# A change to a kernel

A Trainium2 kernel in raw Bass. Each change is traced through the code before it is run; then its result is given, and at the end why.

## The inputs

From the reference program:

~~~python
D_MODEL = 2048
BATCH = 1
SEQ = 256
DEPTH = 2
DIFF_HEADS = 8
DIFF_QK_DIM = 64
DIFF_V_DIM = 128
DIFF_WIDTH = DIFF_HEADS * DIFF_V_DIM
MLA_HEADS = 8
MLA_Q_RANK = 512
MLA_KV_RANK = 512
MLA_NOPE_DIM = 128
MLA_ROPE_DIM = 64
MLA_V_DIM = 128
MLA_WIDTH = MLA_HEADS * MLA_V_DIM
MIX_WIDTH = DIFF_WIDTH + MLA_WIDTH
IN_SIZES = (
    DIFF_HEADS * 2 * DIFF_QK_DIM,
    DIFF_HEADS * 2 * DIFF_QK_DIM,
    DIFF_WIDTH,
    DIFF_WIDTH,
    MLA_Q_RANK,
    MLA_KV_RANK,
    MLA_ROPE_DIM,
    MLA_WIDTH,
)
IN_WIDTH = sum(IN_SIZES)
ROPE_THETA = 10000.0
NUM_BUCKETS = 32
MAX_DISTANCE = 128
BLOCK_Q = 128
EPS = 1e-6
NEG_INF = -1e30
DEPTH_2 = 1
SSM_HEAD_DIM = 64
SSM_HEADS = D_MODEL // SSM_HEAD_DIM
D_SSM = SSM_HEADS * SSM_HEAD_DIM
SSM_GROUPS = 8
HEADS_PER_GROUP = SSM_HEADS // SSM_GROUPS
D_STATE = 128
CONV_WIDTH = 4
SSD_CHUNK = 128
D_XBC = D_SSM + 2 * SSM_GROUPS * D_STATE
ATT_HEAD_DIM = 128
ATT_HEADS = D_MODEL // ATT_HEAD_DIM
D_ATT = ATT_HEADS * ATT_HEAD_DIM
def setup_inputs(seed=0):
    out = dict(first_inputs(seed))
    for name, value in second_inputs(seed + 1).items():
        if name != "x":
            out[name + "_2"] = value
    return out
def setup_inputs(seed=0):
    import zlib
    import numpy as np
    out = dict(_drawn_inputs(seed))
    spreads = {}
    factors = {'diff_subln_g': 5.012, 'mla_q_norm_g': 8.0, 'mla_kv_norm_g': 8.0, 'conv_b_2': 5.491}
    for name, (base, spread) in spreads.items():
        noise = np.random.default_rng([zlib.crc32(name.encode()), seed]).standard_normal(out[name].shape)
        drawn = base * np.exp(spread * noise) if base else spread * noise
        out[name] = __import__('jax').numpy.asarray(drawn.astype(out[name].dtype))
    for name, factor in factors.items():
        out[name] = (out[name] * factor).astype(out[name].dtype)
    return out
~~~

## The kernel

This version passes the check below. Parts that the changes do not touch are left out, as marked.

~~~python
import itertools
import math
from contextlib import ExitStack
import concourse.bass as bass
from concourse import mybir
F32 = mybir.dt.float32
F32R = mybir.dt.float32r
ALU = mybir.AluOpType
ACT = mybir.ActivationFunctionType
P = 128
D = 2048
S = 256
T = S // P
DEPTH = 2
UNIT = 512
KC = 2
CHUNK = KC * UNIT
RING = 4
KT = D // P
# ... lines 20 to 23 left out
MH, NOPE, ROPE, MV = 8, 128, 64, 128
# ... lines 25 to 28 left out
SH, SG, HPG, SN = 32, 8, 4, 128
# ... lines 30 to 35 left out
C_G, C_QG, C_KVG, C_SUB, C_LAM, C_INIT = 0, 16, 20, 24, 152, 408
C_N = 410
B_PRE, B_MLP, B_SSM, B_CW, B_CB, B_DTB, B_AL, B_DS = 0, 16, 32, 48, 176, 208, 240, 272
B_N = 304
ROWS = ((0, P, P), (P, 3 * P, 0))
def unit_order():
# ... lines 42 to 59 left out
    yield ("up", 0), UC
    for g in range(1, GROUPS):
        yield ("up", g), UC
        yield from ((("down", g - 1, i), GT // KC) for i in range(4))
    yield from ((("down", GROUPS - 1, i), GT // KC) for i in range(4))
UNITS = {}
N_CHUNKS = 0
# ... lines 67 to 75 stand in the diff
    for key, n in sizes:
        out[key] = at
        at += n
# ... lines 79 to 93 left out
def build(nc, x, layer_c, w_in, w_uq, w_ukv, w_out, rel_table, block_c, rows_c, w_in_2,
          w_out_2, w_up, w_down, c_ident, c_tri, c_mask, c_bucket, c_rope, out):
    with ExitStack() as ctx:
        def sb(name, shape, dt=F32):
            return ctx.enter_context(nc.sbuf_tensor(name, shape, dt))
        def sem(name):
            return ctx.enter_context(nc.semaphore(name))
        pe, act, dve, pool, sp = nc.tensor, nc.scalar, nc.vector, nc.gpsimd, nc.sync
# ... lines 102 to 109 stand in the diff
        ident = sb("ident", [P, P])
        tri = sb("tri", [P, P])
        ones = sb("ones", [P, P])
        masks = sb("masks", [P, 2, S])
        minus_half = sb("minus_half", [P, 1])
        lc = sb("lc", [P, C_N])
        bc = sb("bc", [P, B_N])
        rope = sb("rope", [P, T, 2, ROPE])
        ARENA = 21 * 1024
        arena = sb("arena", [P, ARENA])
        stat = sb("stat", [P, 128])
        def cut(at, *shape):
            n = math.prod(shape)
            assert at + n <= ARENA, (at, n)
            ap = arena[:, at:at + n]
            if len(shape) == 2:
                return ap.rearrange("p (a b) -> p a b", b=shape[1])
            if len(shape) == 3:
                return ap.rearrange("p (a b c) -> p a b c", b=shape[1], c=shape[2])
# ... lines 129 to 136 stand in the diff
            sem(n) for n in ("ld_x", "ld_table", "ld_const", "ld_layer", "ld_bias"))
        ld_gain, vec_out, stored = sem("ld_gain"), sem("vec_out"), sem("stored")
        rounded, split, used = sem("rounded"), sem("split"), sem("used")
        evac_a, evac_v = sem("evac_a"), sem("evac_v")
        turned, turned_hi, turned_lo = sem("turned"), sem("turned_hi"), sem("turned_lo")
        squares, meaned, powered, diagonal = (
            sem("squares"), sem("meaned"), sem("powered"), sem("diagonal"))
        act_step, dve_step = sem("act_step"), sem("dve_step")
        consts_set, bias_made, bias_act, bias_dve = (
            sem("consts_set"), sem("bias_made"), sem("bias_act"), sem("bias_dve"))
        lam_in, lam_exp = sem("lam_in"), sem("lam_exp")
        scored, maxed, exped, weighed, p_turned, p_copied, applied = (
            sem(n) for n in ("scored", "maxed", "exped", "weighed", "p_turned", "p_copied", "applied"))
        o_squared, finished, out_turned, moved_hi, moved_lo = (
            sem(n) for n in ("o_squared", "finished", "out_turned", "moved_hi", "moved_lo"))
        gate_a, gate_ready = sem("gate_a"), sem("gate_ready")
        kr_turned, kr_back, roped, rope_turned, rope_act, rope_dve = (
            sem(n) for n in ("kr_turned", "kr_back", "roped", "rope_turned", "rope_act", "rope_dve"))
        dt_turned, dt_step, dt_exp, dt_ready, dt_summed, dt_sums_out = (
            sem(n) for n in ("dt_turned", "dt_step", "dt_exp", "dt_ready", "dt_summed", "dt_sums_out"))
        xs_turned, xs_copied, z_gate = sem("xs_turned"), sem("xs_copied"), sem("z_gate")
        cb_made, rows_made, decayed, scan_exp, masked, scan_x, scan_y, y_made = (
# ... lines 159 to 165 stand in the diff
        vec = cut(1024, DH, 512)
        bias = cut(19456, DH, S)
        diags = cut(18176, 4, P)
# ... lines 169 to 172 left out
        kr = cut(13 * 1024 + 256, T, ROPE)
        krd = cut(13 * 1024 + 512, T, 2 * ROPE)
        kr_f = cut(13 * 1024 + 768, S)
# ... lines 176 to 187 left out
        qkT2 = cut(4 * 1024, 32, S)
# ... lines 189 to 191 left out
        dt_f = cut(16896, S)
# ... lines 193 to 196 left out
        dA = cut(A + 4 * n2, T, SH)
        acs = cut(A + 5 * n2, 3, SH)
        aneg = cut(A + 7 * n2, SH)
        xbc = cut(4 * 1024, 32, S)
# ... lines 201 to 203 left out
        dec = cut(G + 1024, HPG, 3 * P)
        xdt = cut(G + 2560, T, HPG, HD)
        yb = cut(G + 3072, T, HPG * HD)
# ... lines 207 to 213 stand in the diff
        ss2 = stat[:, 8:10]
        r1, r_keep, r2 = stat[:, 40:42], stat[:, 42:44], stat[:, 44:46]
        def head_stats(e, maps):
# ... lines 217 to 223 left out
        size, landed_at, slot_sum = [CHUNK] * N_CHUNKS, [0] * N_CHUNKS, [0] * RING
        for key, (_, c0, n) in UNITS.items():
# ... lines 226 to 230 left out
        def sp_program():
# ... lines 232 to 234 left out
            def slot_free(c):
                if c >= RING:
                    sp.wait_ge(split, c - RING + 1)
            def load(c, src, n, k):
                slot_free(c)
                dst = raw[:, c % RING, 0:k * n].rearrange("p (k n) -> p k n", k=k)
                sp.dma_start(dst, src.rearrange("(k p) n -> p k n", p=P)).then_inc(landed[c % RING], 32)
            def unit(key, w, col):
                _, c0, n = UNITS[key]
                for j in range(n):
                    load(c0 + j, w[j * KC * P:(j + 1) * KC * P, col:col + UNIT], UNIT, KC)
            def low_rank(key, w, c_at, c_n, h0, hn):
                _, c0, n = UNITS[key]
                for j in range(n):
                    s = (c0 + j) % RING
                    slot_free(c0 + j)
                    for k in range(KC):
                        dst = raw[:, s, k * UNIT:(k + 1) * UNIT].rearrange("p (h c) -> p h c", h=hn)
                        r0 = (j * KC + k) * P
                        sp.dma_start(dst, w[r0:r0 + P, h0:h0 + hn, c_at:c_at + c_n]).then_inc(landed[s], 16)
            for l in range(DEPTH):
# ... lines 256 to 260 left out
                c0 = UNITS["kr", l][1]
# ... lines 262 to 294 left out
            def down(g):
                for i in range(4):
                    unit(("down", g, i), w_down[g * UNIT:(g + 1) * UNIT, :], i * UNIT)
            unit(("up", 0), w_up, 0)
            for g in range(1, GROUPS):
                unit(("up", g), w_up, g * UNIT)
                down(g - 1)
            down(GROUPS - 1)
# ... lines 303 to 315 stand in the diff
                    for kk in range(KC):
                        k = j * KC + kk
# ... lines 318 to 324 stand in the diff
                            pe.matmul(o, wh, al, start=False, stop=False, skip_group_check=True)
# ... lines 326 to 334 stand in the diff
                    for kk in range(KC):
                        k = j * KC + kk
                        wh, wl = w_hi[:, s, kk * UNIT:(kk + 1) * UNIT], w_lo[:, s, kk * UNIT:(kk + 1) * UNIT]
# ... lines 338 to 359 stand in the diff
                    ins.then_inc(used, 1)
            def turn(phase, kp, src, bank, before, scaled=True):
# ... lines 362 to 364 left out
                for kk in range(2):
                    for t in range(T):
                        k = 2 * kp + kk
                        o = pa[:, bank, kk * S + t * P:kk * S + (t + 1) * P]
# ... lines 369 to 409 left out
            for l in range(DEPTH):
# ... lines 411 to 426 left out
                pe.wait_ge(evac_a, OUT_A["kr", l])
                pe.wait_ge(evac_v, OUT_V["kr", l])
# ... lines 429 to 465 left out
                def latent_hook(j):
                    if j == 0:
                        pe.wait_ge(evac_v, OUT_V["kr", l])
# ... lines 469 to 503 left out
                pe.wait_ge(evac_a, OUT_A["vb", l, 1])
                pe.wait_ge(evac_v, OUT_V["vb", l, 1])
# ... lines 506 to 534 left out
                row_unit(("o_mla", l, 0), a_hi, a_lo, 8, o_mla_hook)
                for i in range(1, 4):
                    row_unit(("o_mla", l, i), a_hi, a_lo, 8)
# ... lines 538 to 542 left out
            have_turned("pre", 0)
            def pre_hook(j):
                if j + 3 < UC:
# ... lines 546 to 554 stand in the diff
            pe.wait_ge(evac_v, OUT_V["v2", 3])
            def dil_score(h):
                g = head_no("dil", 0, h)
                pe.wait_ge(maxed, g)
                q, k = qkT2[:, h, :], qkT2[:, AH + h, :]
                pe.matmul(pa[:, 0, 0:P], q[:, 0:P], k[:, 0:P], start=True, stop=True)
                pe.matmul(pa[:, 0, P:3 * P], q[:, P:S], k[:, 0:S], start=True, stop=True).then_inc(scored, 1)
            def dil_slot(slot):
                for h, (score_at, turn_at, apply_at) in enumerate(DIL_AT):
# ... lines 564 to 574 left out
            pe.wait_ge(evac_v, OUT_V["dt",])
# ... lines 576 to 580 left out
            def turn_x(i):
                b = i % 2
                pe.wait_ge(evac_a, OUT_A["conv", i // 2])
# ... lines 584 to 613 left out
            def scan_score(g):
                b_g, c_g = xbc[:, 16 + g, :], xbc[:, 24 + g, :]
                if g == 0:
                    pe.wait_ge(evac_a, OUT_A["conv", 7])
# ... lines 618 to 661 left out
            for i in range(1, 4):
                row_unit(("o_ssm", i), a_hi, a_lo)
# ... lines 664 to 667 left out
            def mlp_hook(j):
# ... lines 669 to 671 left out
                    have_turned("mlp", j + 1)
            def down(g):
                b = g % 2
# ... lines 675 to 683 stand in the diff
            n_step = 0
            def step(ins):
                nonlocal n_step
                n_step += 1
                ins.then_inc(act_step, 1)
                act.wait_ge(act_step, n_step)
            def no_hook(j):
                pass
            def round_chunk(c):
                if c >= N_CHUNKS:
                    return
                s = c % RING
                act.wait_ge(landed[s], landed_at[c])
                if c >= RING:
# ... lines 698 to 721 stand in the diff
                if gain is None:
                    act.copy(a_hi[:, a0 + 2 * kp:a0 + 2 * kp + 2, :],
                             pa[:, bank, :].rearrange("p (k s) -> p k s", k=2)).then_inc(turned_hi, 1)
                    return
                for kk in range(2):
                    k = 2 * kp + kk
                    ins = act.activation(a_hi[:, a0 + k, :], pa[:, bank, kk * S:(kk + 1) * S], ACT.Copy,
                                         scale=gain[:, k:k + 1])
                ins.then_inc(turned_hi, 1)
            def square(dst, src, total):
                return act.activation(dst, src, ACT.Square, accum_out=total)
            def exp_step(g, e, maps, scores):
                _, neg, den, _ = head_stats(e, maps)
# ... lines 735 to 741 left out
            def p_copy(g):
# ... lines 743 to 745 left out
                act.copy(pt_s, pa[:, 2, 0:3 * P]).then_inc(p_copied, 1)
            def move_hi(g, ot, dst):
                act.wait_ge(out_turned, g + 1)
                act.copy(dst, ot).then_inc(moved_hi, 1)
            diff_ot, mla_ot, tail_ot = pa[:, 3, S:2 * S], pa[:, 1, 0:S], pa[:, 2, 0:S]
            for dst, src in ((bucket[0:33, :], c_bucket), (table[0:32, :], rel_table)):
                act.dma_start(dst, src).then_inc(ld_table, 16)
            for dst, src in ((tri[:, :], c_tri), (masks[:, :, :], c_mask), (bc[:, :], block_c),
                             (rope[:, :, :, :], c_rope)):
                act.dma_start(dst, src).then_inc(ld_const, 16)
            for h in range(0, DH, 2):
                act.wait_ge(bias_made, h + 1)
                act.copy(vec[:, h, :], pa[:, h % 4, :]).then_inc(bias_act, 1)
# ... lines 759 to 765 left out
            for l in range(DEPTH):
# ... lines 767 to 782 left out
                act.wait_ge(evac_v, OUT_V["va_za", l, 3])
                act.wait_ge(evac_a, OUT_A["va_za", l, 3])
# ... lines 785 to 810 left out
                act.wait_ge(evac_a, OUT_A["c", l, 1])
# ... lines 812 to 818 left out
                def latent_hook(j):
                    if j == 0:
                        act.wait_ge(kr_turned, l + 1)
                        act.copy(kr, pa[:, 3, 0:T * ROPE].rearrange("p (t c) -> p t c", t=T)).then_inc(kr_back, 1)
# ... lines 823 to 829 left out
                def rope_out():
                    act.wait_ge(rope_turned, l + 1)
                    act.copy(qrT[:, 0:2, :], pa[:, 0, :].rearrange("p (a s) -> p a s", a=2))
                    act.copy(krT, pa[:, 2, 0:S]).then_inc(rope_act, 1)
# ... lines 834 to 838 left out
                act.wait_ge(evac_v, OUT_V["zb", l, 1])
                act.wait_ge(evac_a, OUT_A["zb", l, 1])
# ... lines 841 to 856 left out
                for i in range(4):
                    unit(("o_mla", l, i), none_out, lambda j: mla_slot(16 + j) if i == 0 else None, late=i == 3)
                    c = slice(i * UNIT, (i + 1) * UNIT)
                    act.wait_ge(evac_v, OUT_V["o_mla", l, i])
# ... lines 861 to 868 left out
            pre_col = bc[:, B_PRE:B_PRE + KT]
            for kp in range(3):
                turn_hi("pre", kp, kp % 2, pre_col)
            def pre_hook(j):
# ... lines 873 to 879 stand in the diff
                for h, (score_at, turn_at, apply_at) in enumerate(DIL_AT):
                    g = head_no("dil", 0, h)
# ... lines 882 to 887 left out
            unit(("dt",), none_out, late=True)
            act.wait_ge(dt_step, 3)
            act.activation(aneg, bc[:, B_AL:B_AL + SH], ACT.Exp)
            act.activation(v1, v1, ACT.Exp).then_inc(dt_exp, 1)
            act.wait_ge(evac_a, OUT_A["z2", 3])
            act.wait_ge(evac_v, OUT_V["z2", 3])
# ... lines 894 to 896 left out
            def conv_slot(slot):
                if slot % 2 == 0 and 2 <= slot <= 16:
                    i = (slot - 2) // 2
                    act.wait_ge(xs_turned, i + 1)
                    act.copy(xs[:, :, 2 * P * i:2 * P * (i + 1)],
                             pa[:, i % 2, :].rearrange("p (t c) -> p t c", t=T)).then_inc(xs_copied, 1)
                if slot >= 24:
# ... lines 904 to 910 stand in the diff
                unit(("conv", i), silu_out, lambda j: conv_slot(UC * (i - 4) + j) if i >= 4 else None)
            def scan_slot(slot):
                for g, (score_at, apply_at) in enumerate(SCAN_AT):
                    if slot == apply_at:
                        act.wait_ge(y_gated, g + 1)
                        for t in range(T):
                            ins = square(ysq, yb[:, t, :], stat[:, 28 + t:29 + t])
                            if t == 0:
                                step(ins)
# ... lines 920 to 932 left out
            for i in range(4):
                unit(("o_ssm", i), none_out, ssm_hook if i == 0 else no_hook, late=i == 3)
                c = slice(i * UNIT, (i + 1) * UNIT)
                act.wait_ge(evac_v, OUT_V["o_ssm", i])
# ... lines 937 to 943 left out
            mlp_col = bc[:, B_MLP:B_MLP + KT]
            for kp in range(4):
                turn_hi("mlp", kp, kp, mlp_col)
            def mlp_hook(j):
                if j + 4 < UC:
# ... lines 949 to 968 stand in the diff
                    unit(("down", g, i), none_out)
            up(0)
            for g in range(1, GROUPS):
                up(g)
                down(g - 1)
            down(GROUPS - 1)
            act.wait_ge(evac_v, OUT_V["down", GROUPS - 1, 3])
# ... lines 976 to 981 left out
        def dve_program():
            n_step = n_mean = 0
            def step(ins):
                nonlocal n_step
                n_step += 1
                ins.then_inc(dve_step, 1)
                dve.wait_ge(dve_step, n_step)
            def no_hook(j):
                pass
            def split_chunk(c):
                if c >= N_CHUNKS:
                    return
                s = c % RING
                dve.wait_ge(rounded, c + 1)
# ... lines 996 to 1023 stand in the diff
                if gain is None:
                    hi = a_hi[:, a0 + 2 * kp:a0 + 2 * kp + 2, :]
                    dve.tensor_tensor(a_lo[:, a0 + 2 * kp:a0 + 2 * kp + 2, :],
                                      pa[:, bank, :].rearrange("p (k s) -> p k s", k=2), hi.bitcast(F32),
                                      ALU.subtract).then_inc(turned_lo, 1)
                    return
                for kk in range(2):
                    k = 2 * kp + kk
                    ins = dve.scalar_tensor_tensor(a_lo[:, a0 + k, :], pa[:, bank, kk * S:(kk + 1) * S],
                                                   gain[:, k:k + 1], a_hi[:, a0 + k, :].bitcast(F32),
                                                   ALU.mult, ALU.subtract)
                ins.then_inc(turned_lo, 1)
            def power(ss, width):
                nonlocal n_mean
                n_mean += 1
                dve.tensor_scalar(ss, ss, 1.0 / width, EPS, ALU.mult, ALU.add).then_inc(meaned, 1)
# ... lines 1040 to 1050 left out
            def max_step(g, e, maps, scores, mask, scale, busy):
                mx, neg, _, _ = head_stats(e, maps)
# ... lines 1053 to 1062 left out
            def reciprocal_step(g, e, maps):
                _, _, den, rec = head_stats(e, maps)
                dve.wait_ge(exped, g + 1)
                step(dve.reciprocal(rec, den))
            def move_lo(g, ot, lo, hi):
                dve.wait_ge(moved_hi, g + 1)
                dve.tensor_tensor(lo, ot, hi.bitcast(F32), ALU.subtract).then_inc(moved_lo, 1)
# ... lines 1070 to 1083 left out
            for l in range(DEPTH):
                dve.wait_ge(ld_layer, 16 * (l + 1))
                for i in range(2):
                    at = C_LAM + 128 * i
# ... lines 1088 to 1091 left out
                step(dve.tensor_tensor(stat[:, 62:63], stat[:, 61:62], stat[:, 60:61], ALU.subtract))
                dve.tensor_tensor(stat[:, 62:63], stat[:, 62:63], lc[:, C_INIT:C_INIT + 1], ALU.subtract)
                g_col = lc[:, C_G:C_G + KT]
# ... lines 1095 to 1099 left out
                for i in range(4):
                    unit(("qk", l, i), cols_out(qkT[:, 4 * i + 2:4 * i + 4, :]), qk_hook if i == 0 else no_hook)
                if l == 0:
                    dve.wait_ge(ld_bias, 16)
# ... lines 1104 to 1111 stand in the diff
                    za = tok[:, t, 1024:2048].rearrange("p (h v) -> p h v", h=DH)
                    gain = lc[:, C_SUB:C_SUB + DV].unsqueeze(1).to_broadcast([P, DH, DV])
                    ins = dve.scalar_tensor_tensor(za, za, lc[:, C_INIT + 1:C_INIT + 2], gain, ALU.mult, ALU.mult)
                step(ins)
                def diff_slot(slot):
                    for h, (score_at, turn_at, apply_at, move_at) in enumerate(DIFF_AT):
                        g = head_no("diff", l, h)
                        if slot == score_at:
                            max_step(g, 0, 2, sc[0], bias[:, h, :], DQK ** -0.5, g - 1)
                            reciprocal_step(g, 0, 2)
                            *_, rec = head_stats(0, 2)
# ... lines 1123 to 1150 left out
                dve.wait_ge(evac_v, OUT_V["c", l, 1])
# ... lines 1152 to 1171 left out
                dve.wait_ge(evac_a, OUT_A["uq_rope", l])
                dve.wait_ge(evac_v, OUT_V["uq_rope", l])
# ... lines 1174 to 1225 left out
                for i in range(4):
                    unit(("o_mla", l, i), add_out(xres, i), lambda j: mla_slot(16 + j) if i == 0 else None,
                         late=i == 3)
                    if l == DEPTH - 1:
# ... lines 1230 to 1232 left out
                        dve.wait_ge(evac_v, OUT_V["o_mla", l, i])
# ... lines 1234 to 1243 left out
            for _ in range(2):
                step(dve.tensor_tensor(ss2, ss2, r_keep, ALU.mult))
            power(ss2, D)
            step(dve.tensor_tensor(r1, r_keep, r2, ALU.mult))
            make_diags(2)
            pre_col = bc[:, B_PRE:B_PRE + KT]
            for kp in range(3):
                turn_lo("pre", kp, kp % 2, pre_col)
            def pre_hook(j):
                if j + 3 < UC:
                    turn_lo("pre", j + 3, (j + 3) % 2, pre_col)
                if j == UC - 1:
# ... lines 1256 to 1262 stand in the diff
                for h, (score_at, turn_at, apply_at) in enumerate(DIL_AT):
                    g = head_no("dil", 0, h)
                    if slot == score_at:
                        max_step(g, h % 2, 1, sc2[h % 2], masks[:, 1, :], AD ** -0.5, g - 2 if h else g - 1)
                        reciprocal_step(g, h % 2, 1)
                    if slot == apply_at:
                        dve.wait_ge(applied, g + 1)
                        *_, rec = head_stats(h % 2, 1)
                        o = pa[:, 3, 0:2 * P].rearrange("p (t v) -> p t v", t=2)
                        for t in range(T):
                            ins = dve.tensor_scalar(v2t[:, t, h * AD:(h + 1) * AD], o[:, t, :], rec[:, t:t + 1], None,
                                                    ALU.mult)
# ... lines 1275 to 1282 stand in the diff
                n_dt += 1
                ins.then_inc(dt_step, 1)
                dve.wait_ge(dt_step, n_dt)
            unit(("dt",), dt_out, late=True)
            dve.wait_ge(dt_turned, 1)
            step(dve.tensor_copy(dt, pa[:, 3, 0:T * SH].rearrange("p (t c) -> p t c", t=T)))
            dt_chain(dve.tensor_tensor(dt, dt, bc[:, B_DTB:B_DTB + SH].unsqueeze(1).to_broadcast([P, T, SH]),
                                       ALU.add))
# ... lines 1291 to 1293 left out
            dt_chain(dve.tensor_scalar(v2, v1, 2.0, None, ALU.add))
# ... lines 1295 to 1304 left out
            dve.scalar_tensor_tensor(dA, dt, -1.0, aneg.unsqueeze(1).to_broadcast([P, T, SH]), ALU.mult,
                                     ALU.mult).then_inc(dt_ready, 1)
            def dt_sums():
                dve.wait_ge(dt_summed, 1)
                dve.tensor_copy(acs[:, 0, :], pa[:, 3, 0:SH])
                step(dve.tensor_copy(acs[:, 2, :], pa[:, 3, SH:2 * SH]))
                dve.tensor_tensor(acs[:, 1, :], acs[:, 0, :], pa[:, 3, 2 * SH:3 * SH],
                                  ALU.subtract).then_inc(dt_sums_out, 1)
            def conv_slot(slot):
                if slot == 19:
                    dt_sums()
# ... lines 1316 to 1326 stand in the diff
                        step(ins)
                        for f in range(4):
# ... lines 1329 to 1335 stand in the diff
            def scan_slot(slot):
                for g, (score_at, apply_at) in enumerate(SCAN_AT):
                    if slot == apply_at:
                        dve.wait_ge(scan_y, g + 1)
                        dve.tensor_tensor(yb, yb, pa[:, 3, :].rearrange("p (t c) -> p t c", t=T),
                                          ALU.add).then_inc(y_made, 1)
# ... lines 1342 to 1351 left out
                    if slot == score_at:
# ... lines 1353 to 1359 left out
                        for r in range(HPG):
                            h = g * HPG + r
                            for blk, t in ((0, 0), (1, 1), (2, 1)):
                                at = (r % 2) * S + t * P
# ... lines 1364 to 1379 left out
            for i in range(4):
# ... lines 1381 to 1384 left out
                dve.wait_ge(evac_v, OUT_V["o_ssm", i])
# ... lines 1386 to 1392 left out
            for n in range(2 * T):
                t, c = n // 2, slice(n % 2 * (D // 2), (n % 2 + 1) * (D // 2))
                dve.scalar_tensor_tensor(xres[:, t, c], tmp[:, t, c], stat[:, 42 + t:43 + t], xres[:, t, c],
                                         ALU.mult, ALU.add).then_inc(x_half, 1)
# ... lines 1397 to 1400 left out
            mlp_col = bc[:, B_MLP:B_MLP + KT]
            for kp in range(4):
                turn_lo("mlp", kp, kp, mlp_col)
            def mlp_hook(j):
                if j + 4 < UC:
                    turn_lo("mlp", j + 4, (j + 4) % 4, mlp_col)
                if j == UC - 2:
# ... lines 1408 to 1419 stand in the diff
            def down(g):
                for i in range(4):
                    unit(("down", g, i), add_out(mix, i))
            up(0)
            for g in range(1, GROUPS):
                up(g)
                down(g - 1)
            down(GROUPS - 1)
            dve.wait_ge(evac_v, OUT_V["down", GROUPS - 1, 3])
# ... lines 1429 to 1434 left out
            for t in range(T):
                dve.scalar_tensor_tensor(xres[:, t, :], tmp[:, t, :], stat[:, 2 + t:3 + t], xres[:, t, :],
                                         ALU.mult, ALU.add).then_inc(x_out, 1)
        def pool_program():
            n_mean = 0
            def power(dst, src):
# ... lines 1441 to 1444 left out
                pool.tensor_tensor(dst, src, minus_half[:, 0:1].to_broadcast([P, n]), ALU.pow).then_inc(powered, 1)
            def load_layer(l):
                pool.dma_start(lc[:, :], layer_c[l * P:(l + 1) * P, :]).then_inc(ld_layer, 16)
            def load_gain(i, dst):
                pool.dma_start(dst, rows_c[i * P:(i + 1) * P, :]).then_inc(ld_gain, 16)
# ... lines 1450 to 1563 left out
~~~

## The check

Each version is built for the chip and then run in the instruction-level simulator with its race detector on. The run must end, and the outputs must be finite and agree with the reference within bounds. A version can fail by a data race, a semaphore race, a deadlock, NaN or inf, wrong values, a read of memory that it has not written, or a refusal by the build. The simulator fills memory that was never written with NaN and refuses most reads of bytes that still belong to an earlier tile.

## Change 1, to the kernel above

~~~diff
--- before.py
+++ after.py
@@ -67,9 +67,22 @@
 for _key, _n in unit_order():
     UNITS[_key] = (len(UNITS), N_CHUNKS, _n)
     N_CHUNKS += _n
+BANKS, BEFORE = {}, {}
+_holder = {}
+for _u, _key in enumerate(UNITS):
+    if (_key[0] == "up" and _key[1] > 0) or (_key[0] == "qk2" and _key[1] % 2 == 1):
+        BANKS[_key] = (4, 5, 6, 7)
+    elif _key[0] in ("up", "qk2"):
+        BANKS[_key] = (0, 1, 2, 3)
+    elif _key[0] == "down":
+        BANKS[_key] = (0, 1) if _key[2] % 2 == 0 else (2, 3)
+    else:
+        BANKS[_key] = (0, 1) if _u % 2 == 0 else (2, 3)
+    BEFORE[_key] = max((_holder[b] for b in BANKS[_key] if b in _holder), default=None)
+    _holder.update({b: _u for b in BANKS[_key]})
 ACT_KEEPS_OUT = ("kr", "dt", "o_diff", "o_mla", "o_ssm", "down")
 OUT_A = dict(zip(UNITS, itertools.accumulate(key[0] not in ACT_KEEPS_OUT for key in UNITS)))
-OUT_V = dict(zip(UNITS, itertools.accumulate(key[0] != "up" for key in UNITS)))
+OUT_V = dict(zip(UNITS, itertools.accumulate(1 for key in UNITS)))
 KEYS = list(UNITS)
 def offsets(*sizes):
     at, out = 0, {}
@@ -102,8 +115,8 @@
         raw = sb("raw", [P, RING, CHUNK])
         w_hi = sb("w_hi", [P, RING, CHUNK], F32R)
         w_lo = sb("w_lo", [P, RING, CHUNK], F32R)
-        a_hi = sb("a_hi", [P, KT, S], F32R)
-        a_lo = sb("a_lo", [P, KT, S], F32R)
+        a = sb("a", [P, KT, 2, S], F32R)
+        a_hi, a_lo = a[:, :, 0, :], a[:, :, 1, :]
         b_hi = sb("b_hi", [P, 8, S], F32R)
         b_lo = sb("b_lo", [P, 8, S], F32R)
         xres = sb("xres", [P, T, D])
@@ -129,8 +142,10 @@
             return ap
         def flat(ap):
             return ap.rearrange("p a s -> p (a s)")
-        pg = ctx.enter_context(nc.psum_tensor("pg", [P, 2, 2, 512], F32))
-        pa = ctx.enter_context(nc.psum_tensor("pa", [P, 4, 512], F32))
+        ps = ctx.enter_context(nc.psum_tensor("ps", [P, 8, 512], F32))
+        pa = ps[:, 4:8, :]
+        def bank(key, i):
+            return ps[:, BANKS[key][i], :]
         bias_dram = nc.dram_tensor("bias_scratch", (P, DH, 512), F32, kind="Internal").ap()
         landed = [sem(f"landed{s}") for s in range(RING)]
         ld_x, ld_table, ld_const, ld_layer, ld_bias = (
@@ -159,7 +174,7 @@
             sem(n) for n in ("cb_made", "rows_made", "decayed", "scan_exp", "masked", "scan_x",
                              "scan_y", "y_made"))
         y_gated, y_squared, scan_out = sem("y_gated"), sem("y_squared"), sem("scan_out")
-        hidden_r, hidden = sem("hidden_r"), sem("hidden")
+        hidden_sq, hidden_r, hidden = sem("hidden_sq"), sem("hidden_r"), sem("hidden")
         gained, x_half, gain_free, x_out = sem("gained"), sem("x_half"), sem("gain_free"), sem("x_out")
         bucket = cut(0, 512)
         table = cut(512, DH)
@@ -207,7 +222,7 @@
         ysq = cut(G + 3584, HPG * HD)
         mix = cut(4 * 1024, T, D)
         tmp3 = cut(12 * 1024, T, D)
-        h_t = cut(0, 2, 2, UNIT)
+        h_t = arena[:, 0:4 * UNIT].rearrange("p (b f s) -> p b f s", b=2, f=4)
         parts = stat[:, 0:4 * T].rearrange("p (t i) -> p t i", t=T)
         gained_parts = stat[:, 16:16 + 4 * T].rearrange("p (t i) -> p t i", t=T)
         two = stat[:, 12:16].rearrange("p (t i) -> p t i", t=T)
@@ -303,13 +318,13 @@
         def pe_program():
             def no_hook(j):
                 pass
-            def begin(u):
-                if u >= 2:
-                    pe.wait_ge(evac_a, OUT_A[KEYS[u - 2]])
-                    pe.wait_ge(evac_v, OUT_V[KEYS[u - 2]])
+            def begin(key):
+                if BEFORE[key] is not None:
+                    pe.wait_ge(evac_a, OUT_A[KEYS[BEFORE[key]]])
+                    pe.wait_ge(evac_v, OUT_V[KEYS[BEFORE[key]]])
             def col_unit(key, a0=0, hook=no_hook):
-                u, c0, chunks = UNITS[key]
-                begin(u)
+                _, c0, chunks = UNITS[key]
+                begin(key)
                 for j in range(chunks):
                     s = (c0 + j) % RING
                     pe.wait_ge(split, c0 + j + 1)
@@ -318,7 +333,7 @@
                         for f in range(4):
                             wh = w_hi[:, s, kk * UNIT + f * P:kk * UNIT + (f + 1) * P]
                             wl = w_lo[:, s, kk * UNIT + f * P:kk * UNIT + (f + 1) * P]
-                            o = pg[:, u % 2, f // 2, (f % 2) * S:(f % 2 + 1) * S]
+                            o = bank(key, f // 2)[:, (f % 2) * S:(f % 2 + 1) * S]
                             ah, al = a_hi[:, a0 + k, :], a_lo[:, a0 + k, :]
                             first, final = k == 0 and f % 2 == 0, k == chunks * KC - 1
                             pe.matmul(o, wh, ah, start=first, stop=False, skip_group_check=True)
@@ -326,9 +341,26 @@
                             ins = pe.matmul(o, wl, ah, start=False, stop=final, skip_group_check=True)
                     ins.then_inc(used, 1)
                     hook(j)
+            def wide_unit(key, hook=no_hook):
+                _, c0, chunks = UNITS[key]
+                begin(key)
+                for j in range(chunks):
+                    s = (c0 + j) % RING
+                    pe.wait_ge(split, c0 + j + 1)
+                    for kk in range(KC):
+                        k = j * KC + kk
+                        for f in range(4):
+                            wh = w_hi[:, s, kk * UNIT + f * P:kk * UNIT + (f + 1) * P]
+                            wl = w_lo[:, s, kk * UNIT + f * P:kk * UNIT + (f + 1) * P]
+                            pe.matmul(bank(key, f), wh, a[:, k, :, :].rearrange("p i s -> p (i s)"),
+                                      start=k == 0, stop=False, skip_group_check=True)
+                            ins = pe.matmul(bank(key, f)[:, 0:S], wl, a_hi[:, k, :], start=False,
+                                            stop=k == chunks * KC - 1, skip_group_check=True)
+                    ins.then_inc(used, 1)
+                    hook(j)
             def row_unit(key, hi, lo, a0=0, hook=no_hook):
-                u, c0, chunks = UNITS[key]
-                begin(u)
+                _, c0, chunks = UNITS[key]
+                begin(key)
                 for j in range(chunks):
                     s = (c0 + j) % RING
                     pe.wait_ge(split, c0 + j + 1)
@@ -338,22 +370,22 @@
                         for t in range(T):
                             ah = hi[:, a0 + k, t * P:(t + 1) * P]
                             al = lo[:, a0 + k, t * P:(t + 1) * P]
-                            o = pg[:, u % 2, t, :]
+                            o = bank(key, t)
                             pe.matmul(o, ah, wh, start=k == 0, stop=False)
                             pe.matmul(o, ah, wl, start=False, stop=False)
                             ins = pe.matmul(o, al, wh, start=False, stop=k == chunks * KC - 1)
                     ins.then_inc(used, 1)
                     hook(j)
             def narrow_unit(key, n, kc):
-                u, c0, chunks = UNITS[key]
-                begin(u)
+                _, c0, chunks = UNITS[key]
+                begin(key)
                 for j in range(chunks):
                     s = (c0 + j) % RING
                     pe.wait_ge(split, c0 + j + 1)
                     for kk in range(kc):
                         k = j * kc + kk
                         wh, wl = w_hi[:, s, kk * n:(kk + 1) * n], w_lo[:, s, kk * n:(kk + 1) * n]
-                        o = pg[0:n, u % 2, 0, 0:S]
+                        o = bank(key, 0)[0:n, 0:S]
                         pe.matmul(o, wh, a_hi[:, k, :], start=k == 0, stop=False)
                         pe.matmul(o, wh, a_lo[:, k, :], start=False, stop=False)
                         ins = pe.matmul(o, wl, a_hi[:, k, :], start=False, stop=k == chunks * kc - 1)
@@ -546,9 +578,9 @@
                     turn("pre", j + 3, y_tiles, (j + 3) % 2, 2)
                 if j + 1 < UC:
                     have_turned("pre", j + 1)
-            col_unit(("qk2", 0), 0, pre_hook)
+            wide_unit(("qk2", 0), pre_hook)
             for i in range(1, 8):
-                col_unit(("qk2", i))
+                wide_unit(("qk2", i))
             for i in range(4):
                 row_unit(("v2", i), a_hi, a_lo)
             pe.wait_ge(evac_a, OUT_A["v2", 3])
@@ -675,9 +707,9 @@
                 pe.wait_ge(hidden, g + 1)
                 for i in range(4):
                     row_unit(("down", g, i), b_hi[:, 4 * b:4 * b + 4, :], b_lo[:, 4 * b:4 * b + 4, :])
-            col_unit(("up", 0), 0, mlp_hook)
+            wide_unit(("up", 0), mlp_hook)
             for g in range(1, GROUPS):
-                col_unit(("up", g))
+                wide_unit(("up", g))
                 down(g - 1)
             down(GROUPS - 1)
         def act_program():
@@ -698,24 +730,29 @@
                     act.wait_ge(used, c - RING + 1)
                 act.copy(w_hi[:, s, 0:size[c]], raw[:, s, 0:size[c]]).then_inc(rounded, 1)
             def unit(key, evac, hook=no_hook, late=False):
-                u, c0, chunks = UNITS[key]
+                _, c0, chunks = UNITS[key]
                 for j in range(chunks):
                     if not (late and j == chunks - 1):
                         round_chunk(c0 + j + RING)
                     hook(j)
                 act.wait_ge(used, c0 + chunks)
-                evac(u % 2)
+                evac(key)
                 if late:
                     round_chunk(c0 + chunks - 1 + RING)
             def rows_out(dst):
-                def evac(par):
-                    act.copy(dst, pg[:, par, 0, :]).then_inc(evac_a, 1)
+                def evac(key):
+                    act.copy(dst, bank(key, 0)).then_inc(evac_a, 1)
                 return evac
             def cols_out(dst):
-                def evac(par):
-                    act.copy(dst, pg[:, par, 0, :].rearrange("p (f s) -> p f s", f=2)).then_inc(evac_a, 1)
+                def evac(key):
+                    act.copy(dst, bank(key, 0).rearrange("p (f s) -> p f s", f=2)).then_inc(evac_a, 1)
                 return evac
-            def none_out(par):
+            def lows_out(dst):
+                def evac(key):
+                    b = BANKS[key][0]
+                    act.copy(dst, ps[:, b:b + 4, S:2 * S]).then_inc(evac_a, 1)
+                return evac
+            def none_out(key):
                 pass
             def turn_hi(phase, kp, bank, gain=None, a0=0):
                 act.wait_ge(turned, TURN[phase] + kp + 1)
@@ -873,7 +910,7 @@
                 if j + 3 < UC:
                     turn_hi("pre", j + 3, (j + 3) % 2, pre_col)
             for i in range(8):
-                unit(("qk2", i), cols_out(qkT2[:, 4 * i:4 * i + 2, :]), pre_hook if i == 0 else no_hook)
+                unit(("qk2", i), lows_out(qkT2[:, 4 * i:4 * i + 4, :]), pre_hook if i == 0 else no_hook)
             for i in range(4):
                 unit(("v2", i), rows_out(v2t[:, 0, i * UNIT:(i + 1) * UNIT]))
             def dil_slot(slot):
@@ -904,7 +941,7 @@
                     act.wait_ge(used, UNITS["conv", 7][1] + slot - 24 + 1)
                     turn_hi("att", slot - 24, 2 + slot % 2)
             for i in range(8):
-                def silu_out(par):
+                def silu_out(key):
                     act.wait_ge(evac_v, OUT_V["conv", i])
                     t4 = xbc[:, 4 * i:4 * i + 4, :]
                     act.activation(t4, t4, ACT.Silu).then_inc(evac_a, 1)
@@ -949,20 +986,14 @@
                     turn_hi("mlp", j + 4, (j + 4) % 4, mlp_col)
             def up(g):
                 b = g % 2
-                def evac(par):
+                def evac(key):
+                    if g >= 2:
+                        act.wait_ge(hidden, g - 1)
+                    lows_out(h_t[:, b, :, :])(key)
                     for i in range(2):
-                        r = h_t[:, b, i, :]
-                        if g >= 2:
-                            act.wait_ge(hidden, g - 1)
-                        ins = act.activation(r, pg[:, par, i, :], ACT.Relu)
-                        if i == 0:
-                            step(ins)
-                        else:
-                            ins.then_inc(evac_a, 1)
-                            act.wait_ge(evac_a, OUT_A["up", g])
-                        step(act.activation(r, r, ACT.Square))
+                        act.wait_ge(hidden_sq, 2 * g + i + 1)
                         act.copy(b_hi[:, 4 * b + 2 * i:4 * b + 2 * i + 2, :],
-                                 r.rearrange("p (f s) -> p f s", f=2)).then_inc(hidden_r, 1)
+                                 h_t[:, b, 2 * i:2 * i + 2, :]).then_inc(hidden_r, 1)
                 unit(("up", g), evac, mlp_hook if g == 0 else no_hook)
             def down(g):
                 for i in range(4):
@@ -996,28 +1027,31 @@
                 dve.tensor_tensor(w_lo[:, s, 0:size[c]], raw[:, s, 0:size[c]],
                                   w_hi[:, s, 0:size[c]].bitcast(F32), ALU.subtract).then_inc(split, 1)
             def unit(key, evac, hook=no_hook, late=False):
-                u, c0, chunks = UNITS[key]
+                _, c0, chunks = UNITS[key]
                 for j in range(chunks):
                     if not (late and j == chunks - 1):
                         split_chunk(c0 + j + RING)
                     hook(j)
                 dve.wait_ge(used, c0 + chunks)
-                evac(u % 2)
+                evac(key)
                 if late:
                     split_chunk(c0 + chunks - 1 + RING)
             def rows_out(dst):
-                def evac(par):
-                    dve.tensor_copy(dst, pg[:, par, 1, :]).then_inc(evac_v, 1)
+                def evac(key):
+                    dve.tensor_copy(dst, bank(key, 1)).then_inc(evac_v, 1)
                 return evac
             def cols_out(dst):
-                def evac(par):
-                    dve.tensor_copy(dst, pg[:, par, 1, :].rearrange("p (f s) -> p f s", f=2)).then_inc(evac_v, 1)
+                def evac(key):
+                    dve.tensor_copy(dst, bank(key, 1).rearrange("p (f s) -> p f s", f=2)).then_inc(evac_v, 1)
                 return evac
+            def highs_in(dst, key, f, n):
+                b = BANKS[key][f]
+                return dve.tensor_tensor(dst, dst, ps[:, b:b + n, 0:S], ALU.add)
             def add_out(dst, i):
-                def evac(par):
+                def evac(key):
                     d = [dst[:, t, i * UNIT:(i + 1) * UNIT] for t in range(T)]
-                    dve.tensor_tensor(d[0], d[0], pg[:, par, 0, :], ALU.add)
-                    dve.tensor_tensor(d[1], d[1], pg[:, par, 1, :], ALU.add).then_inc(evac_v, 1)
+                    dve.tensor_tensor(d[0], d[0], bank(key, 0), ALU.add)
+                    dve.tensor_tensor(d[1], d[1], bank(key, 1), ALU.add).then_inc(evac_v, 1)
                 return evac
             def turn_lo(phase, kp, bank, gain=None, a0=0):
                 dve.wait_ge(turned_hi, TURN[phase] + kp + 1)
@@ -1104,8 +1138,8 @@
                     dve.wait_ge(ld_const, 64)
                 for i in range(4):
                     unit(("va_za", l, i), rows_out(tok[:, 1, i * UNIT:(i + 1) * UNIT]))
-                def kr_out(par):
-                    dve.tensor_copy(kr_f[0:ROPE, :], pg[0:ROPE, par, 0, 0:S]).then_inc(evac_v, 1)
+                def kr_out(key):
+                    dve.tensor_copy(kr_f[0:ROPE, :], bank(key, 0)[0:ROPE, 0:S]).then_inc(evac_v, 1)
                 unit(("kr", l), kr_out, late=True)
                 dve.wait_ge(gate_a, 2 * l + 1)
                 for t in range(T):
@@ -1256,7 +1290,10 @@
                     for t in range(T):
                         dve.tensor_scalar(xres[:, t, :], tmp[:, t, :], r_keep[:, t:t + 1], None, ALU.mult)
             for i in range(8):
-                unit(("qk2", i), cols_out(qkT2[:, 4 * i + 2:4 * i + 4, :]), pre_hook if i == 0 else no_hook)
+                def wide_out(key):
+                    dve.wait_ge(evac_a, OUT_A[key])
+                    highs_in(qkT2[:, 4 * i:4 * i + 4, :], key, 0, 4).then_inc(evac_v, 1)
+                unit(("qk2", i), wide_out, pre_hook if i == 0 else no_hook)
             for i in range(4):
                 unit(("v2", i), rows_out(v2t[:, 1, i * UNIT:(i + 1) * UNIT]))
             def dil_slot(slot):
@@ -1275,8 +1312,8 @@
                         ins.then_inc(finished, 1)
             for i in range(4):
                 unit(("z2", i), rows_out(z[:, 1, i * UNIT:(i + 1) * UNIT]), lambda j: dil_slot(UC * i + j))
-            def dt_out(par):
-                dve.tensor_copy(dt_f[0:SH, :], pg[0:SH, par, 0, 0:S]).then_inc(evac_v, 1)
+            def dt_out(key):
+                dve.tensor_copy(dt_f[0:SH, :], bank(key, 0)[0:SH, 0:S]).then_inc(evac_v, 1)
             n_dt = 0
             def dt_chain(ins):
                 nonlocal n_dt
@@ -1316,11 +1353,11 @@
                 if slot >= 24:
                     turn_lo("att", slot - 24, 2 + slot % 2)
             for i in range(8):
-                def taps_out(par):
-                    ps = [pg[:, par, f // 2, (f % 2) * S:(f % 2 + 1) * S] for f in range(4)]
+                def taps_out(key):
+                    sums = [bank(key, f // 2)[:, (f % 2) * S:(f % 2 + 1) * S] for f in range(4)]
                     for f in range(4):
                         at = 4 * i + f
-                        ins = dve.tensor_scalar(flat(xbc[:, at:at + 1, :]), ps[f],
+                        ins = dve.tensor_scalar(flat(xbc[:, at:at + 1, :]), sums[f],
                                                 bc[:, B_CW + 4 * at + 3:B_CW + 4 * at + 4],
                                                 bc[:, B_CB + at:B_CB + at + 1], ALU.mult, ALU.add)
                     for j in (1, 2, 3):
@@ -1329,7 +1366,7 @@
                             at = 4 * i + f
                             dst = flat(xbc[:, at:at + 1, j:S])
                             tap = B_CW + 4 * at + 3 - j
-                            ins = dve.scalar_tensor_tensor(dst, ps[f][:, 0:S - j], bc[:, tap:tap + 1], dst,
+                            ins = dve.scalar_tensor_tensor(dst, sums[f][:, 0:S - j], bc[:, tap:tap + 1], dst,
                                                            ALU.mult, ALU.add)
                     ins.then_inc(evac_v, 1)
                 unit(("conv", i), taps_out, lambda j: conv_slot(UC * (i - 4) + j) if i >= 4 else None)
@@ -1408,12 +1445,18 @@
                     step(dve.memset(mix, 0.0))
             def up(g):
                 b = g % 2
-                def evac(par):
+                def evac(key):
+                    r = [h_t[:, b, 2 * i:2 * i + 2, :] for i in range(2)]
+                    dve.wait_ge(evac_a, OUT_A[key])
+                    highs_in(r[0], key, 0, 2)
+                    highs_in(r[1], key, 2, 2).then_inc(evac_v, 1)
+                    dve.wait_ge(evac_v, OUT_V[key])
+                    for i in range(2):
+                        dve.scalar_tensor_tensor(r[i], r[i], 0.0, r[i], ALU.max, ALU.mult).then_inc(hidden_sq, 1)
                     for i in range(2):
                         dve.wait_ge(hidden_r, 2 * g + i + 1)
-                        r3 = h_t[:, b, i, :].rearrange("p (f s) -> p f s", f=2)
                         hi = b_hi[:, 4 * b + 2 * i:4 * b + 2 * i + 2, :]
-                        ins = dve.tensor_tensor(b_lo[:, 4 * b + 2 * i:4 * b + 2 * i + 2, :], r3, hi.bitcast(F32),
+                        ins = dve.tensor_tensor(b_lo[:, 4 * b + 2 * i:4 * b + 2 * i + 2, :], r[i], hi.bitcast(F32),
                                                 ALU.subtract)
                     ins.then_inc(hidden, 1)
                 unit(("up", g), evac, mlp_hook if g == 0 else no_hook)
~~~

### Trace

1. Inventory of the hunks.
 - Module level: adds `BANKS`, `BEFORE`, `_holder`; `OUT_V` now counts every unit, `up` included.
 - SBUF: `a_hi` and `a_lo` become strided views of one `a` [P, KT, 2, S].
 - PSUM: `pg` and `pa` become one `ps` of 8 banks, with `pa = ps[:, 4:8, :]` and `bank(key, i)`.
 - Semaphores: adds `hidden_sq`.
 - `h_t`: same 2048 floats from arena 0, reshaped to (b, f, s).
 - PE: `begin(key)` waits on `BEFORE`; new `wide_unit`; `row_unit`, `col_unit`, `narrow_unit` use `bank`; `qk2` and `up` become wide.
 - ACT: evac functions take `key`; `lows_out` added for `qk2` and `up`; Relu and Square leave `up`.
 - DVE: evac functions take `key`; `highs_in`, `wide_out`, the new `up` evac; `ps` in `taps_out` renamed `sums`.

2. Sizes. `a` holds 16*2*256 = 8192 elements per partition, equal to the two old tensors. `ps` is 8*2 KiB = 16 KiB, all of PSUM, as `pg` plus `pa` were. `h_t` ends at 2048 as before. One semaphore is added; about a hundred names are visible against the 256 on the core, of which some are reserved. No space fault.

3. Names. `turn_hi(phase, kp, bank, ...)` and `turn` take `bank` as a parameter, which shadows the function, and inside they use only `pa[:, bank, :]`. The old local `ps` in `taps_out` would have hidden the tensor; it is renamed. Whether an omitted line rebinds `a` or mentions `pg` is not visible.

4. Is the wide matmul arithmetic right? At k = 0, f = 0: `a[:, k, :, :].rearrange("p i s -> p (i s)")` is 512 contiguous F32R elements, hi then lo. The output `bank(key, f)` is 512 fp32, exactly one bank, the limit in the Trainium skill (PSUM page). `start=k == 0` clears and overwrites the whole bank: 0:S gets wh·ah, S:2S gets wh·al. Then `wl`·`ah` goes to 0:S with start=False; the bits are set, so it adds. For k = 1..15 both accumulate. Low half plus high half gives the three products of the old `col_unit`. The four f groups own four different banks, so no start clears a neighbour. S:2S never gets stop=True; `skip_group_check=True` is given, and the PSUM page says last_mm has no observable effect. Closed.

5. Bank ownership by hand.
 - Early units alternate (0,1) and (2,3), holder u-2, same as the old rule.
 - `qk2,0`: banks 0-3, max holder `o_mla` 3 of the last layer. PE waits for its evac_v; DVE does that evac without needing qk2, so there is no cycle.
 - `qk2,1`: banks 4-7, `BEFORE` None. `qk2,2`: holder `qk2,0`. `qk2,7`: holder `qk2,5`.
 - `v2,0` and `v2,1`: holder `qk2,6`. `v2,2`: holder `v2,0`.
 - `up,0`: holder `o_ssm` 3. `up,1`: holder `qk2,7`. `up,2`: holder `up,1`.
 - `down 0,0` and `0,1`: holder `up,0`. `0,2`: holder `0,0`. `down 1,0`: holder `down 0,2`.
 Taking the max suffices because each engine evacuates units in unit order.

6. `qk2,1` has no wait: can it overwrite `pa` banks 4-5 while ACT or DVE still read the pre turns? `qk2,0` calls `pre_hook`, and `have_turned("pre", j + 1)` runs for j = 0..6, so kp 7 is awaited before chunk 7. The body of `have_turned` is omitted, but PE reads both `a_hi` and `a_lo` after it, so both evacuations have to be covered. Banks 6-7 were last read by the MLA tail: `p_copy` and the read of `applied`, whose results `o_mla` consumed earlier. Ordered.

7. Same question for `up,1`. The mlp turns use banks kp % 4 of `pa`, the last four being kp 4..7. `have_turned("mlp", j + 1)` in `up,0` reaches 7, so all four banks are free. Dil and scan reads lie before the turns. In the other direction, `dil_score` writes `pa` bank 0 only after evac_a and evac_v of `v2,3`, later than `qk2,7`. Closed.

8. ACT against DVE on one bank in `qk2`. ACT reads `ps[:, b:b + 4, S:2 * S]` and increments evac_a; DVE does `dve.wait_ge(evac_a, OUT_A[key])` before reading 0:S of those banks. Without that wait this would be a collision. Multi-bank reads by one instruction are allowed by the Trainium skill (advanced details page). Shapes are both [P, 4, 256]. `highs_in` has one PSUM input and one SBUF input, legal for VectorE. PE writes the other four banks meanwhile, and `begin` waits for both engines before reuse.

9. ACT now also writes `qkT2` rows 4i+2 and 4i+3, formerly DVE's. Are older DVE reads there ordered? For i = 0 ACT has waited on `used` of `qk2,0`, which follows DVE's last `turn_lo`. DVE work after that is the `xres` scaling, reading `tmp`, whose cut is not printed. ACT already wrote rows 0-1 at arena 4096 at this moment; only floats 4608..5119 are new. For i = 1 the needed splits of its last four chunks come after that DVE hook. No visible conflict.

10. `up` evac, g = 0. ACT: lows into `h_t[:, 0]`, evac_a. DVE waits, adds banks 0-1 into r[0], banks 2-3 into r[1], increments evac_v, then waits for `OUT_V[key]` itself, closing its own read-after-write. max(r, 0)*r equals relu squared; `hidden_sq` becomes 1, 2. ACT waits 1 and 2, copies, `hidden_r` 1, 2. DVE waits 1 and 2, writes `b_lo`, `hidden` 1. PE needs 1.
 g = 1: b = 1, banks 4-7, `hidden_sq` 3, 4. g = 2: ACT waits `hidden` 1, so DVE's reads of slot 0 ended, and through `hidden_r` ACT's own copies too. In general `hidden_sq` ends at 2*GROUPS, matching 2g+i+1.

11. Can ACT and DVE wait on each other? Both finish their eight round and split steps before evac. ACT increments evac_a before its first `hidden_sq` wait; DVE issues both squares before its first `hidden_r` wait. No cycle. PE in `down(g-1)` needs `hidden` g, the `split` of its chunks and evacuations already due.

12. `b_hi` reuse in `up(g)`: the halves were read by `down(g-2)`, for which both ACT and DVE wait on `used` in their own `down` before `up(g)`. Still holds.

13. Counts: every printed evac of a unit increments evac_v once, `up` now included through r[1]. On evac_a, `lows_out` increments once for `qk2` and `up`. `step` no longer runs in ACT's `up`, and its counter is local, so nothing else shifts.

14. Interleaving of `a`: `turn_hi` writes [P,2,256] with row step 512, and `turn_lo` the other halves of the same rows after `turned_hi`. Different kp touch different rows. The copy shapes agree, with no merge of a and s in printed lines.

15. Weighing: no fault found. The riskiest new access is `qk2,1` writing banks 4-7 with `BEFORE` None, closed by `have_turned("pre", j + 1)`; next is DVE's read of banks ACT has just read, closed by the evac_a wait. The remainder is omitted lines using `a`, `pg` or flattened views. The forecast is that the version passes.

Verdict before the run: it passes the check (chance of passing: 88 in 100).

### Result

The version passed the check. It also gave the right result on a Trainium2 chip.

## Why change 1 passed

A near version failed with a data race:

~~~text
PsumBankConflict: PSUM bank conflict (core 0): PE WRITE(ps) and the earlier Activation READ(ps) both use PSUM bank 5, partitions 0-31, and nothing orders them: the earlier instruction is Activation instruction #1051 and engine PE is only synchronized with Activation instructions through #1049.
Prior Instruction I-19079 : ACT Activation out=[dt.float32r@a_set+1536:[[8192, 128], [1, 256]]] in=[dt.float32@ps_set+2816:[[4096, 128], [1, 256]], 0, dt.float32@bc_set+19:[[304, 128], [1, 1]], 0] func=ActivationFunctionType.Copy  update:S[turned_hi]++1
[cut]
~~~

From that version to this one:

~~~diff
--- before.py
+++ after.py
@@ -71,7 +71,7 @@
 _holder = {}
 for _u, _key in enumerate(UNITS):
-    if _key[0] == "up" or (_key[0] == "qk2" and _key[1] % 2 == 1):
+    if (_key[0] == "up" and _key[1] > 0) or (_key[0] == "qk2" and _key[1] % 2 == 1):
         BANKS[_key] = (4, 5, 6, 7)
-    elif _key[0] == "qk2":
+    elif _key[0] in ("up", "qk2"):
         BANKS[_key] = (0, 1, 2, 3)
     elif _key[0] == "down":
~~~

While PE accumulates `("up", 0)`, the "mlp" turns still pass through `pa[:, bank, :]`, and `pa = ps[:, 4:8, :]`. With `turn_hi("mlp", kp, kp, mlp_col)` for kp 0..3 and `(j + 4) % 4` later, they use banks 4 to 7. The line that keeps them apart is `(_key[0] == "up" and _key[1] > 0)`: `("up", 0)` gets banks 0-3.

The near version gave every "up" unit banks 4-7. Its message fits a turn of that phase. Offset 2816 = 5*512 + 256 is bank 5, second half; `a_set+1536` is row 3 of `a_hi`; `bc_set+19` is `B_MLP` + 3. So the ACT read is kp = 1, kk = 1. PE was synchronized only through #1049, likely the end of kp 0. The PE write is likely the first chunk's `bank(key, 1)`, issued before PE had waited for the read of kp 1.

`("up", 1)` may take banks 4-7 because `have_turned("mlp", j + 1)` runs inside `("up", 0)`. `("qk2", 0)` and `("qk2", 1)` follow the same pattern with the "pre" turns.

The rule is in the PSUM skill page and the message: two engines on one bank and quadrant need an ordering, even at different columns.

The trace in hindsight. The forecast was right. Steps 6 and 7 carried it: the first users of banks 4-7 come after the turns. Step 5 listed `("up", 0)` with holder `o_ssm` 3, but no step asked why it must stay off banks 4-7, which is the near version's fault. Step 2 is false in a harmless count: "about a hundred names are visible"; the printed lines create 79 semaphores. Steps 6 and 7 rest on the omitted body of `have_turned` and of part of `mlp_hook`, step 6 also on omitted MLA-tail lines, and step 9 on the unprinted cut of `tmp`. The pass settles those, and the doubts about omitted uses of `a` and `pg`, for this version.

To carry over. When a matmul unit is moved onto PSUM banks that also stage transposes, check whether the transposes feeding that same unit are still being read from those banks, since a table of earlier unit holders such as `BEFORE` does not record them.
